# A change to a kernel

A Trainium2 kernel in Tile for eight cores. Each change is traced through the code before it is run; then its result is given, and at the end why.

## The inputs

From the reference program:

~~~python
D_MODEL = 1024
BATCH = 1
SEQ = 2048
DEPTH = 1
CTX_LEN = 256
GRID_W = 64
HG_HEADS = 8
HG_HEAD_DIM = 128
HG_WIDTH = HG_HEADS * HG_HEAD_DIM
CONV_GROUPS = 8
CONV_WIDTH = 1024
CONV_K = 3
MIX_WIDTH = HG_WIDTH + CONV_WIDTH
HG_COLS = 5 * HG_WIDTH
CONV_COLS = 4 * CONV_WIDTH
IN_COLS = HG_COLS + CONV_COLS
CHUNK = 64
EPS = 1e-6
kernel_name = 'hymba_hgrn2_shortconv_prefix_dit'
_drawn_inputs = setup_float32
def setup_float32(seed: int = 0) -> dict:
    key = jax.random.key(0)
    ks = jax.random.split(key, 13)
    f32 = jnp.float32
    x = jax.random.normal(ks[0], (BATCH, SEQ, D_MODEL), f32)
    c = jax.random.normal(ks[1], (BATCH, D_MODEL), f32)
    ctx = jax.random.normal(ks[2], (BATCH, CTX_LEN, D_MODEL), f32)
    c_ctx = jax.random.normal(ks[3], (D_MODEL,), f32)
    norm_w = 1.0 + 0.02 * jax.random.normal(ks[4], (DEPTH, D_MODEL), f32)
    w_ada = 0.5 * D_MODEL ** -0.5 * jax.random.normal(ks[5], (DEPTH, D_MODEL, 3 * D_MODEL), f32)
    b_ada = 0.02 * jax.random.normal(ks[6], (DEPTH, 3 * D_MODEL), f32)
    w_in = D_MODEL ** -0.5 * jax.random.normal(ks[7], (DEPTH, D_MODEL, IN_COLS), f32)
    hg_lb_logits = 0.1 * jax.random.normal(ks[8], (2, DEPTH + 1, HG_WIDTH), f32)
    hg_onorm_w = 1.0 + 0.02 * jax.random.normal(ks[9], (DEPTH, HG_HEAD_DIM), f32)
    conv_w = CONV_K ** -0.5 * jax.random.normal(ks[10], (DEPTH, CONV_K, CONV_WIDTH), f32)
    w_out = MIX_WIDTH ** -0.5 * jax.random.normal(ks[11], (DEPTH, MIX_WIDTH, D_MODEL), f32)
    final_norm_w = 1.0 + 0.02 * jax.random.normal(ks[12], (D_MODEL,), f32)
    return {'x': x, 'c': c, 'ctx': ctx, 'c_ctx': c_ctx, 'norm_w': norm_w, 'w_ada': w_ada,
            'b_ada': b_ada, 'w_in': w_in, 'hg_lb_logits': hg_lb_logits, 'hg_onorm_w': hg_onorm_w,
            'conv_w': conv_w, 'w_out': w_out, 'final_norm_w': final_norm_w}
def setup_float32(seed=0):
    import zlib
    import numpy as np
    out = dict(_drawn_inputs(seed))
    spreads = {}
    factors = {'ctx': 64.0,
     'c_ctx': 64.0,
     'norm_w': 6.53,
     'b_ada': 2.905,
     'hg_lb_logits': 33.684,
     'hg_onorm_w': 64.0,
     'final_norm_w': 8.357}
    for name, (base, spread) in spreads.items():
        noise = np.random.default_rng([zlib.crc32(name.encode()), seed]).standard_normal(out[name].shape)
        drawn = base * np.exp(spread * noise) if base else spread * noise
        out[name] = __import__('jax').numpy.asarray(drawn.astype(out[name].dtype))
    for name, factor in factors.items():
        out[name] = (out[name] * factor).astype(out[name].dtype)
    return out
def setup_inputs():
    return {k: jnp.asarray(v).astype(jnp.bfloat16) for k, v in setup_float32(0).items()}
~~~

## The kernel

This version passes the check below. Parts that the changes do not touch are left out, as marked.

~~~python
from concourse import mybir
import concourse.bass as bass
from concourse.masks import make_identity
from concourse.libnrt import (
    PhysicalAddress,
    get_dma_mask_from_physical,
    logical_to_physical_core_id,
)
BF = mybir.dt.bfloat16
F32 = mybir.dt.float32
I32 = mybir.dt.int32
U16 = mybir.dt.uint16
A = mybir.AluOpType
AF = mybir.ActivationFunctionType
EPS = 1e-6
MESH = ("core_a", "core_b", "hbm")
GROUPS = [list(range(8))]
def input_shard_spec():
    return {
        "w_ada": (None, None, MESH),
        "b_ada": (None, MESH),
# ... lines 22 to 24 left out
def kernel(tc, ins, outs):
    nc = tc.nc
    out = outs[0]
    V, G, S, PE, SY = nc.vector, nc.gpsimd, nc.scalar, nc.tensor, nc.sync
    pid = SY.partition_id()
    with (
        tc.sbuf_pool(name="cst", bufs=1) as cst,
        tc.sbuf_pool(name="wk", bufs=1) as wk,
        tc.psum_pool(name="psum", bufs=2) as pp,
    ):
# ... lines 35 to 47 stand in the diff
        G.dma_start(out=rows[15:16, :], in_=ins["hg_onorm_w"][:, :])
        xo = [cst.tile([128, 1024], BF, name=f"xo{h}") for h in range(2)]
        xc = cst.tile([32, 1024], BF, name="xc", tag="xc")
        for h in range(2):
            for gg in range(2):
                SY.dma_start(out=xo[h][64 * gg:64 * gg + 64, :],
                             in_=ins["x"][0, bass.ds(pid * 64 + 512 * (2 * h + gg), 64), :])
        SY.dma_start(out=xc[:], in_=ins["ctx"][0, bass.ds(pid * 32, 32), :])
# ... lines 56 to 69 stand in the diff
        V.memset(ones[:], 1.0)
        mhalf = cst.tile([128, 4], F32, name="mhalf")
        V.memset(mhalf[:], -0.5)
        ip = cst.tile([128, 32], I32, name="ip")
        it = cst.tile([128, 32], I32, name="it")
        G.iota(ip[:], pattern=[[0, 32]], base=0, channel_multiplier=1)
        G.iota(it[:], pattern=[[1, 32]], base=0, channel_multiplier=0)
        V.tensor_scalar(out=ip[:], in0=ip[:], scalar1=31, scalar2=None, op0=A.bitwise_and)
        V.tensor_tensor(out=ip[:], in0=ip[:], in1=it[:], op=A.bitwise_xor)
        masks = cst.tile([128, 5, 32], U16, name="masks")
        for l in range(5):
# ... lines 81 to 113 stand in the diff
            x = (xo + [xc])[h]
            S.activation(out=junk[0:n, :], in_=x[:], func=AF.Square, accum_out=ssq[0:n, h:h + 1])
            sl = slice(h, h + 1)
            G.tensor_scalar(out=rr[0:n, sl], in0=ssq[0:n, sl], scalar1=1.0 / 1024, scalar2=EPS, op0=A.mult, op1=A.add)
            G.tensor_tensor(out=rr[0:n, sl], in0=rr[0:n, sl], in1=mhalf[0:n, 0:1], op=A.pow)
            dg = wk.tile([128, 128], BF, name="dg", tag="dg", bufs=2)
            V.tensor_scalar(out=dg[0:n, 0:n], in0=ident[0:n, 0:n], scalar1=rr[0:n, sl], scalar2=None, op0=A.mult)
            pts = []
            for b in range(2):
                pt = bank("pj" if h == 0 else "cj" if h == 1 else "tp", f"pt{h}b{b}")
                for k in range(4):
                    PE.matmul(pt[:, k * n:(k + 1) * n], lhsT=x[:, (4 * b + k) * 128:(4 * b + k + 1) * 128],
                              rhs=dg[0:n, 0:n], start=True, stop=True)
                pts.append(pt)
            return pts
        def evac(h, pts):
            n, v = (128, 0) if h < 2 else (32, 1)
            for k in range(8):
                i = pts[k // 4][:, (k % 4) * n:(k % 4 + 1) * n]
                if h < 2:
                    i = i.rearrange("p (g t) -> p g t", g=2)
                    o = hs[h][:, k]
                else:
                    o = hs[h][:, k, :]
                if k < 4:
                    V.tensor_scalar(out=o, in0=i, scalar1=gs[:, v, k:k + 1],
                                    scalar2=sh[:, v, k:k + 1], op0=A.mult, op1=A.add)
                else:
# ... lines 142 to 150 stand in the diff
            n = NCH[h]
            T.append([cst.tile([128, 2, 128 >> l, n], F32, name=f"T{h}{l}", tag=f"T{n}_{l}", bufs=2 if l == 7 else 1) for l in range(8)])
            th.append([T[h][0][:, d] for d in range(2)])
            T16.append([cst.tile([128, 2, 128 >> l, n], BF, name=f"Tb{h}{l}", tag=f"Tb{n}_{l}") for l in range(7)])
            K.append(cst.tile([128, 2, 128, n], BF, name=f"K{h}"))
            VT.append(cst.tile([128, n, 128], BF, name=f"VT{h}"))
            if h < 2:
                Q.append(cst.tile([128, 2, 128, n], BF, name=f"Q{h}"))
                q.append(cst.tile([128, 128, n], BF, name=f"q{h}", tag="q", bufs=2))
        def place(g):
            return (g // 2, 4 * (g % 2), 4) if g < 4 else (2, 0, 2)
        pend, ready = [], []
        def block(tag, name, steps, evac):
            while sum(t == tag for t, _, _ in pend) > 1:
                flush(1)
            ps = bank(tag, name)
            for u in steps(ps):
                u()
                yield
            pend.append((tag, name, lambda: evac(ps)))
        def flush(n=None):
            for _ in range(len(pend) if n is None else n):
                _, name, ev = pend.pop(0)
                ev()
                ready.append(name)
        def cols_of(j, g):
            n = 512 if g < 4 else 256
            def steps(ps):
                return [lambda k=k: PE.matmul(ps[:, 0:n], lhsT=W[j][:, k, :], rhs=hT[g][:, k, :],
                                              start=(k == 0), stop=(k == 7)) for k in range(8)]
            return steps
        def zblock(g, d):
            h, c0, n = place(g)
            def evac(ps):
                f = th[h][d][:, :, c0:c0 + n]
                S.activation(out=f.rearrange("p t c -> p c t"),
                             in_=ps[:, 0:128 * n].rearrange("p (c t) -> p c t", t=128), func=AF.Tanh, scale=0.5)
                S.activation(out=f, in_=f, func=AF.Identity, scale=fb[:, d:d + 1], bias=fa[:, d:d + 1])
            return block("pj", f"z{g}{d}", cols_of(2 + d, g), evac)
        def qblock(g):
            h, c0, n = place(g)
            def evac(ps):
                S.activation(out=q[h][:, :, c0:c0 + n].rearrange("p t c -> p c t"),
                             in_=ps[:].rearrange("p (c t) -> p c t", t=128), func=AF.Copy)
            return block("pj", f"q{g}", cols_of(0, g), evac)
        def vblock(g):
            h, c0, n = place(g)
            def steps(ps):
                def unit(i, k0):
                    for k in range(k0, k0 + 4):
                        PE.matmul(ps[:, i * 128:(i + 1) * 128], lhsT=hT[g][:, k, 128 * i:128 * i + 128],
                                  rhs=W[1][:, k, :], start=(k == 0), stop=(k == 7))
                return [lambda i=i, k0=k0: unit(i, k0) for i in range(n) for k0 in (0, 4)]
            def evac(ps):
                S.activation(out=VT[h][:, c0:c0 + n, :].rearrange("p c v -> p (c v)"), in_=ps[:, 0:128 * n], func=AF.Copy)
            return block("pj", f"v{g}", steps, evac)
# ... lines 207 to 217 stand in the diff
            n, c = NCH[h], 1 << l
            x = arr[:, :, :, :].rearrange("p m (b e i) c -> p m b e i c", e=2, i=c)
            t = T16[h][l][:].rearrange("p d (b e) c -> p d b e c", e=2)
            dT, dA = d
            nb = 64 >> l
            a = x[:, dA, :, e]
            return V.tensor_tensor(out=a, in0=a,
                            in1=t[:, dT, :, 1 - e, :].unsqueeze(2).broadcast_to([128, nb, c, n]), op=A.mult)
# ... lines 226 to 231 left out
        def interleaved(arr, l, j, ch):
            c = 1 << l
            full = arr[:]
            pstride = full.ap[0][0]
            off = full.offset + (32 * j) * 8 + ch
            return bass.AP(full.tensor, off, [[pstride, 128], [2 * c * 8, 16 // c], [128 * 8 + c * 8, 2], [8, c]])
# ... lines 238 to 244 stand in the diff
                            [[full.ap[0][0], 128], [2 * c * 8, 64 // c], [128 * 8 + c * 8, 2], [1, 8 * c]]))
            return x
        At = []
        def intra(h, nf):
            At.append(cst.tile([128, 8, 128], BF, name=f"At{h}"))
            at = At[h]
            D = wk.tile([128, 8, 32], BF, name="D", tag="D", bufs=2)
            kd = cst.tile([128, 128, 8], BF, name="kd", tag="xc")
            V.tensor_tensor(out=kd[:], in0=K[h][:, 0], in1=K[h][:, 1], op=A.add)
            ps = bank("lv", f"lvd{h}")
            for ch in range(8):
                for j in range(4):
                    b = slice(32 * j, 32 * j + 32)
# ... lines 258 to 264 stand in the diff
            for l in range(5):
                flush()
                fill(nf)
                ps = bank("lv", f"lv{l}h{h}")
                for ch in range(8):
                    for j in range(4):
                        PE.matmul(ps[32 * j:32 * j + 32, 32 * ch:32 * ch + 32], lhsT=x[:, 32 * j:32 * j + 32, ch],
                                  rhs=interleaved(Q[h], l, j, ch), start=True, stop=True, tile_position=(0, 32 * j))
                V.copy_predicated(out=D[:], mask=masks[:, l, :].unsqueeze(1).broadcast_to([128, 8, 32]),
                                  data=ps[:, 0:256].rearrange("p (c t) -> p c t", t=32))
# ... lines 275 to 281 stand in the diff
                b = slice(32 * j, 32 * j + 32)
                V.tensor_copy(out=at[b, :, b], in_=D[b, :, :])
            flush()
            fill(nf)
            ps = bank("lv", f"lv5h{h}")
            for ch in range(8):
                for j in range(4):
                    b = slice(32 * j, 32 * j + 32)
                    o = slice(32 * (j ^ 1), 32 * (j ^ 1) + 32)
                    PE.matmul(ps[b, 32 * ch:32 * ch + 32], lhsT=K[h][:, j & 1, b, ch], rhs=Q[h][:, (j & 1) ^ 1, o, ch],
                              start=True, stop=True, tile_position=(0, 32 * j))
            for j in range(4):
                b = slice(32 * j, 32 * j + 32)
                o = slice(32 * (j ^ 1), 32 * (j ^ 1) + 32)
                S.activation(out=at[b, :, o], in_=ps[b, 0:256].rearrange("p (c t) -> p c t", t=32), func=AF.Copy)
            update(h, 5)
            yield 5
            flush()
            fill(nf)
            ps = bank("lv", f"lv6h{h}")
            for ch in range(8):
                for j in range(4):
                    b = slice(32 * j, 32 * j + 32)
                    e = j // 2
                    o = slice(64 * (1 - e), 64 * (1 - e) + 64)
                    PE.matmul(ps[b, 64 * ch:64 * ch + 64], lhsT=K[h][:, e, b, ch], rhs=Q[h][:, 1 - e, o, ch],
                              start=True, stop=True, tile_position=(0, 32 * j))
            for e in range(2):
                b = slice(64 * e, 64 * e + 64)
                o = slice(64 * (1 - e), 64 * (1 - e) + 64)
# ... lines 312 to 315 left out
        def ktrans(h):
            n = NCH[h]
            for d in range(2):
                ps = bank("tp", f"kt{h}{d}", BF, 1024)
                for ch in range(n):
                    PE.transpose(ps[:, ch * 128:(ch + 1) * 128], K[h][:, d, :, ch], ident[:])
                S.activation(out=KT[h][:, d].rearrange("p c k -> p (c k)"), in_=ps[:, 0:128 * n], func=AF.Copy)
# ... lines 323 to 326 left out
        def ubank(d, chunks):
            ps = bank(("tp", "pj")[d], f"u{d}c{chunks[0]}")
            for i, c in enumerate(chunks):
                h, ch = (2, c - 16) if c >= 16 else (c // 8, c % 8)
                PE.matmul(ps[:, 128 * i:128 * i + 128], lhsT=KT[h][:, d, ch, :], rhs=VT[h][:, ch, :], start=True, stop=True)
            return ps
        def decay(d, c):
            h, ch = (2, c - 16) if c >= 16 else (c // 8, c % 8)
            return T[h][7][:, d, 0, ch:ch + 1]
        def ctx_states():
            for d in range(2):
# ... lines 338 to 340 left out
                V.scalar_tensor_tensor(out=state(d, 0 if d == 0 else 15), in0=sctx[:, d, :], scalar=decay(d, order[1]),
                                       in1=ps[:, 128:256], op0=A.mult, op1=A.add)
        def chain(plan):
            banks = [ubank(d, ch) for d, ch in plan]
            for i in range(4):
                for (d, ch), ps in zip(plan, banks):
                    c = ch[i]
                    nx = c + 1 if d == 0 else c - 1
# ... lines 349 to 359 stand in the diff
            h, c0 = g // 2, 4 * (g % 2)
            po = bank("lv" if g >= 2 else "pj", f"po{g}")
            for i in range(4):
                ch, c = c0 + i, 4 * g + i
                o = po[:, i * 128:(i + 1) * 128]
                PE.matmul(o, lhsT=VT[h][:, ch, :], rhs=At[h][:, ch, :], start=True, stop=False)
                PE.matmul(o, lhsT=state(0, c), rhs=Q[h][:, 1, :, ch], start=False, stop=False)
                PE.matmul(o, lhsT=state(1, c), rhs=Q[h][:, 0, :, ch], start=False, stop=True)
            yield
            sq = wk.tile([128, 512], BF, name="sq", tag="sq", bufs=2)
            S.activation(out=sq[:], in_=po[:], func=AF.Square)
            p2 = bank("tp", f"pss{g}")
            for i in range(4):
                PE.matmul(p2[:, i:i + 1], lhsT=sq[:, 128 * i:128 * i + 128], rhs=ones[:, 0:1], start=True, stop=True)
            r4 = wk.tile([128, 4], F32, name="r4", tag="r4", bufs=2)
            V.tensor_scalar(out=r4[:], in0=p2[:, 0:4], scalar1=1.0 / 128, scalar2=EPS, op0=A.mult, op1=A.add)
            G.tensor_tensor(out=r4[:], in0=r4[:], in1=mhalf[:], op=A.pow)
            yield
            pr = bank("tp", f"pr{g}")
            d4 = wk.tile([128, 4, 128], BF, name="d4", tag="d4", bufs=1)
            for i in range(4):
                V.tensor_scalar(out=d4[:, i, :], in0=ident[:], scalar1=r4[:, i:i + 1], scalar2=None, op0=A.mult)
            PE.matmul(pr[:], lhsT=ones[:], rhs=d4[:].rearrange("p i t -> p (i t)"), start=True, stop=True)
            yield
            rs_ = wk.tile([128, 512], BF, name="rs_", tag="sq", bufs=2)
            S.activation(out=rs_[:], in_=pr[:], func=AF.Copy)
            y1 = wk.tile([128, 512], BF, name="y1", tag="y1", bufs=1)
            V.scalar_tensor_tensor(out=y1[:], in0=po[:], scalar=cols[:, 31:32], in1=rs_[:], op0=A.mult, op1=A.mult)
            V.tensor_tensor(out=slot(yhg, g), in0=byrank(y1[:]), in1=byrank(sg[g][:]), op=A.mult)
# ... lines 389 to 392 left out
        def conv(g):
            cg = wk.tile([128, 512], BF, name="cg", tag="cg", bufs=2)
            sl = wk.tile([128, 512], BF, name="sl", tag="sl", bufs=2)
            u = up[g % 2]
            a = [wk.tile([128, 8, 64], BF, name=f"cva{t}", tag=f"cva{t}", bufs=1) for t in range(3)]
            def e_cg(ps):
                S.activation(out=cg[:], in_=ps[:], func=AF.Copy)
            def e_h(ps):
                V.tensor_tensor(out=u[:, :, 1:65], in0=ps[:].rearrange("p (r w) -> p r w", w=64),
                                in1=cg[:].rearrange("p (r w) -> p r w", w=64), op=A.mult)
                for t in range(3):
                    V.tensor_scalar(out=a[t][:], in0=u[:, :, t:t + 64], scalar1=cols[:, 28 + t:29 + t], scalar2=None, op0=A.mult)
                V.tensor_tensor(out=a[0][:], in0=a[0][:], in1=a[1][:], op=A.add)
                V.tensor_tensor(out=a[0][:], in0=a[0][:], in1=a[2][:], op=A.add)
            def e_gate(ps):
                S.activation(out=sl[:], in_=ps[:], func=AF.Silu)
            def e_bg(ps):
# ... lines 410 to 436 stand in the diff
        for v in range(2):
            V.scalar_tensor_tensor(out=gs[:, v, :], in0=adav[:, v, 8:16], scalar=1.0,
                                   in1=cols[:, 16:24], op0=A.add, op1=A.mult)
            V.tensor_copy(out=sh[:, v, :], in_=adav[:, v, 0:8])
        fa = cst.tile([128, 2], F32, name="fa")
        fb = cst.tile([128, 2], F32, name="fb")
        dl = cst.tile([128, 2], F32, name="dl")
        lg = cols[:, 24:28].rearrange("p (a b) -> p a b", b=2)
        V.tensor_tensor(out=dl[:], in0=lg[:, :, 0], in1=lg[:, :, 1], op=A.subtract)
        S.activation(out=dl[:], in_=dl[:], func=AF.Tanh, scale=0.5)
        V.tensor_scalar(out=fb[:], in0=dl[:], scalar1=-0.25, scalar2=0.25, op0=A.mult, op1=A.add)
        V.tensor_scalar(out=fa[:], in0=dl[:], scalar1=0.25, scalar2=0.75, op0=A.mult, op1=A.add)
        evac(0, p0)
# ... lines 450 to 470 stand in the diff
        order.__enter__()
        arrive(0, i0)
        arrive(1, i1)
        def work():
            for g in (0, 1):
                for d in range(2):
# ... lines 477 to 494 stand in the diff
                yield from conv(g)
        stream = work()
        def fill(n):
            for _ in range(n):
                next(stream, None)
        def until(name):
            while name not in ready:
                if not any(nm == name for _, nm, _ in pend):
# ... lines 503 to 511 stand in the diff
        arrive(3, i3)
        arrive(4, i4)
        started = False
        for l in intra(0, 6):
# ... lines 516 to 528 stand in the diff
        pg = bank("tp", "pg")
# ... lines 530 to 580 stand in the diff
            gens = list(gens)
            while gens:
                for it in list(gens):
                    if next(it, "end") == "end":
# ... lines 585 to 645 stand in the diff
~~~

## The check

Each version is built for the chip and then run in the instruction-level simulator with its race detector on. The run must end, and the outputs must be finite and agree with the reference within bounds. A version can fail by a data race, a semaphore race, a deadlock, NaN or inf, wrong values, a read of memory that it has not written, or a refusal by the build. The simulator fills memory that was never written with NaN and refuses most reads of bytes that still belong to an earlier tile. Tile gives a tile its slot at its first write; tiles of one tag take their slots in the order in which the code first writes them, while other ready work may be reordered; a deadlock over slots is found when the kernel is built.

## Change 1, to the kernel above

~~~diff
--- before.py
+++ after.py
@@ -35,13 +35,13 @@
         def bank(tag, name, dt=F32, n=512):
             return pp.tile([128, n], dt, name=name, tag=tag)
         S.preload_act_table_set("silu_and_others")
-        crow = cst.tile([16, 128], BF, name="crow")
-        rows = cst.tile([19, 128], BF, name="rows")
+        crow = cst.tile([19, 128], BF, name="crow")
+        rows = cst.tile([16, 128], BF, name="rows")
         S.dma_start(out=crow[0:8, :], in_=ins["c"][0].rearrange("(k p) -> k p", p=128))
         SY.dma_start(out=crow[8:16, :], in_=ins["c_ctx"][:].rearrange("(k p) -> k p", p=128))
         wada = cst.tile([128, 8, 384], BF, name="wada", tag="ycv0")
         S.dma_start(out=wada[:], in_=ins["w_ada"][0].rearrange("(k p) c -> p k c", p=128))
-        SY.dma_start(out=rows[16:19, :], in_=ins["b_ada"][0].rearrange("(k p) -> k p", p=128))
+        SY.dma_start(out=crow[16:19, :], in_=ins["b_ada"][0].rearrange("(k p) -> k p", p=128))
         G.dma_start(out=rows[0:8, :], in_=ins["norm_w"][0].rearrange("(k p) -> k p", p=128))
         G.dma_start(out=rows[8:12, :], in_=ins["hg_lb_logits"][:, :, :].rearrange("a b p -> (a b) p"))
         G.dma_start(out=rows[12:15, :], in_=ins["conv_w"][0])
@@ -56,14 +56,12 @@
         W = [cst.tile([128, 8, 128], BF, name=f"W{j}", tag=f"W{j}") for j in range(9)]
         wv = ins["w_in"][0].rearrange("(k p) (j c) -> p j k c", p=128, j=9)
         wo = [None] + [cst.tile([128, 4, 1024], BF, name=f"wo{q_}") for q_ in range(1, 4)]
-        wos = cst.tile([128, 3, 4, 128], BF, name="wos", tag="KT8", bufs=2)
-        wos0 = cst.tile([128, 4, 128], BF, name="wos0")
+        wos = cst.tile([128, 4, 4, 128], BF, name="wos", tag="ycv0")
         woc = ins["w_out"][0].rearrange("(q k p) c -> p q k c", p=128, k=4)
         def load_w(j, after=None):
             if after is not None:
                 V.tensor_copy(out=W[j][0:1, 0, 0:1], in_=after)
             return SY.dma_start(out=W[j][:], in_=wv[:, j, :, bass.ds(pid * 128, 128)])
-        load_w(2)
         ident = cst.tile([128, 128], BF, name="ident")
         make_identity(nc, ident[:])
         ones = cst.tile([128, 128], BF, name="ones")
@@ -81,33 +79,41 @@
             V.tensor_scalar(out=masks[:, l, :], in0=ip[:], scalar1=float(1 << l), scalar2=None, op0=A.is_ge)
         startup = tc.manual_schedule(engines={mybir.EngineType.PE, mybir.EngineType.Activation, mybir.EngineType.DVE})
         startup.__enter__()
+        warm = bank("lv", "warm")
+        def keep_warm(n, rhs):
+            for _ in range(n):
+                PE.matmul(warm[:, 0:128], lhsT=ones[:], rhs=rhs, start=True, stop=True)
         pc0 = bank("tp", "pc0", BF, 1024)
-        PE.transpose(pc0[:, 0:16], crow[:, :], ident[0:16, 0:16])
+        PE.transpose(pc0[:, 0:19], crow[:, :], ident[0:19, 0:19])
         sc = cst.tile([128, 2, 8], BF, name="sc")
         S.activation(out=sc[:].rearrange("p a k -> p (a k)"), in_=pc0[:, 0:16], func=AF.Silu)
+        cols = cst.tile([128, 35], F32, name="cols")
+        V.tensor_copy(out=cols[:, 32:35], in_=pc0[:, 16:19])
+        keep_warm(10, ones[:])
         pada = bank("tp", "pada")
         for b in range(3):
             for k in range(8):
                 PE.matmul(pada[:, 2 * b:2 * b + 2], lhsT=wada[:, k, b * 128:(b + 1) * 128],
                           rhs=sc[:, :, k], start=(k == 0), stop=(k == 7))
-        pcol = bank("lv", "pcol", BF, 1024)
-        PE.transpose(pcol[:, 0:19], rows[:, :], ident[0:19, 0:19])
-        cols = cst.tile([128, 35], F32, name="cols")
-        V.tensor_copy(out=cols[:, 16:35], in_=pcol[:, 0:19])
         ada1 = cst.tile([128, 3, 2], F32, name="ada1")
         ada = cst.tile([128, 8, 6], F32, name="ada")
         V.tensor_tensor(out=ada1[:], in0=pada[:, 0:6].rearrange("p (b v) -> p b v", b=3),
                         in1=cols[:, 32:35].unsqueeze(2).broadcast_to([128, 3, 2]), op=A.add)
+        pcol = bank("lv", "pcol", BF, 1024)
+        PE.transpose(pcol[:, 0:16], rows[:, :], ident[0:16, 0:16])
+        V.tensor_copy(out=cols[:, 16:32], in_=pcol[:, 0:16])
+        keep_warm(16, ones[:])
+        load_w(2, ada1[0:1, 0, 0:1])
         load_w(3, ada1[0:1, 0, 0:1])
         hT = [cst.tile([128, 8, 512 if g < 4 else 256], BF, name=f"hT{g}", tag=f"hT{g}") for g in range(5)]
-        acc = tc.collective(replica_groups=GROUPS, shared_outs=[ada[:]] + [t[:] for t in hT + wo[1:]], sems=9)
+        acc = tc.collective(replica_groups=GROUPS, shared_outs=[ada[:]] + [t[:] for t in hT + wo[1:]], sems=10)
         cc = acc.__enter__()
         inc = cc.remote_dma_broadcast_einops(
             ada[:], ada1[:].rearrange("p b v -> p (b v)"), remote_sem=cc.sems[5], repeat="R p f -> S p R f")
         cc.wait_inc(cc.sems[5], inc, acquire=[ada[:]])
         ssq = cst.tile([128, 3], F32, name="ssq")
         rr = cst.tile([128, 3], F32, name="rr")
-        junk = cst.tile([128, 1024], BF, name="junk")
+        junk = cst.tile([128, 1024], BF, name="junk", tag="X0")
         hs = [cst.tile([128, 8, 2, 64], BF, name=f"hs{h}", tag=f"hs{h}") for h in range(2)] + [cst.tile([128, 8, 32], BF, name="hs2")]
         def stats(h):
             n = 128 if h < 2 else 32
@@ -142,9 +148,17 @@
                     S.activation(out=o, in_=i, func=AF.Identity, scale=gs[:, v, k:k + 1], bias=sh[:, v, k:k + 1])
         def share(g):
             src = hs[g // 2][:, :, g % 2, :] if g < 4 else hs[2][:]
+            if g == 0:
+                return [cc.remote_dma_broadcast_einops(hT[0][:, 4 * i:4 * i + 4], src[:, 4 * i:4 * i + 4],
+                                                       remote_sem=cc.sems[(0, 9)[i]], repeat="R p k t -> S p k (R t)")
+                        for i in range(2)]
             return cc.remote_dma_broadcast_einops(hT[g][:], src, remote_sem=cc.sems[g], repeat="R p k t -> S p k (R t)")
         def arrive(g, inc):
-            cc.wait_inc(cc.sems[g], inc, acquire=[hT[g][:]])
+            if g == 0:
+                for i in range(2):
+                    cc.wait_inc(cc.sems[(0, 9)[i]], inc[i], acquire=[hT[0][:, 4 * i:4 * i + 4]])
+            else:
+                cc.wait_inc(cc.sems[g], inc, acquire=[hT[g][:]])
         NCH = (8, 8, 2)
         th, T, T16, K, Q, q, VT = [], [], [], [], [], [], []
         for h in range(3):
@@ -207,11 +221,13 @@
         def kprep(h):
             for d in range(2):
                 V.tensor_scalar(out=K[h][:, d], in0=th[h][d], scalar1=-1.0, scalar2=1.0, op0=A.mult, op1=A.add)
-        def tree(h):
+        def tree(h, eng=None):
             for l in range(7):
                 src = T[h][l][:].rearrange("p d (b e) c -> p (d b) e c", e=2)
                 G.tensor_tensor(out=T[h][l + 1][:].rearrange("p d b c -> p (d b) c"),
                                 in0=src[:, :, 0, :], in1=src[:, :, 1, :], op=A.mult)
+                if eng is not None and l < 6:
+                    eng.tensor_copy(out=T16[h][l + 1][:], in_=T[h][l + 1][:])
         def cast(h, l):
             S.activation(out=T16[h][l][:], in_=T[h][l][:], func=AF.Copy)
         def scale_blocks(h, l, arr, d, e):
@@ -238,7 +254,7 @@
         def merged(arr, l):
             c = 1 << l
             full = arr[:]
-            x = cst.tile([128, 128, 8], BF, name="X", tag=f"hs{l % 2}")
+            x = cst.tile([128, 128, 8], BF, name="X", tag=f"X{l % 2}")
             S.activation(
                 out=x[:].rearrange("p (b e i) c -> p b e (i c)", e=2, i=c), func=AF.Copy,
                 in_=bass.AP(full.tensor, full.offset,
@@ -258,7 +274,8 @@
                     PE.matmul(ps[b, 32 * ch:32 * ch + 32], lhsT=kd[:, b, ch], rhs=q[h][:, b, ch],
                               start=True, stop=True, tile_position=(0, 32 * j))
             x = merged(K[h], 0)
-            cast(h, 1)
+            if h == 0:
+                cast(h, 1)
             S.activation(out=D[:].rearrange("p c t -> p (c t)"), in_=ps[:, 0:256], func=AF.Copy)
             V.tensor_tensor(out=Q[h][:, 1], in0=q[h][:], in1=T16[h][0][:, 0], op=A.mult)
             V.tensor_tensor(out=Q[h][:, 0], in0=q[h][:], in1=T16[h][0][:, 1], op=A.mult)
@@ -275,7 +292,7 @@
                 update(h, l)
                 if l < 4:
                     x = merged(K[h], l + 1)
-                if l < 5:
+                if h == 0 and l < 5:
                     cast(h, l + 2)
                 yield l
             for j in range(4):
@@ -349,11 +366,11 @@
                     if 0 <= nx <= 15:
                         V.scalar_tensor_tensor(out=state(d, nx), in0=state(d, c), scalar=decay(d, c),
                                                in1=ps[:, 128 * i:128 * i + 128], op0=A.mult, op1=A.add)
-        yhg = [cst.tile([128, 8, 128], BF, name=f"yhg{h}") for h in range(2)]
-        ycv = [cst.tile([128, 8, 128], BF, name=f"ycv{h}", tag=f"ycv{h}") for h in range(2)]
+        yhg = [cst.tile([128, 8, 64], BF, name=f"yhg{g}") for g in range(4)]
+        ycv = [cst.tile([128, 8, 64], BF, name=f"ycv{g}", tag="ycv0" if g == 2 else f"ycv{g}") for g in range(4)]
         sg = [cst.tile([128, 512], BF, name=f"sg{g}", tag=f"sg{g}") for g in range(4)]
         def slot(y, g):
-            return y[g // 2][:, :, 64 * (g % 2):64 * (g % 2) + 64]
+            return y[g][:]
         def byrank(a):
             return a.rearrange("p (r i) -> p r i", i=64)
         def outputs(g):
@@ -410,27 +427,24 @@
                 bv = wk.tile([128, 512], BF, name="bv", tag="bv", bufs=2)
                 V.tensor_tensor(out=bv[:], in0=ps[:], in1=a[0][:].rearrange("p r w -> p (r w)"), op=A.mult)
                 V.tensor_tensor(out=slot(ycv, g), in0=byrank(bv[:]), in1=byrank(sl[:]), op=A.mult)
-                if g % 2:
-                    send(1, g // 2)
+                send(1, g)
             for j, ev in ((7, e_cg), (5, e_h), (8, e_gate), (6, e_bg)):
                 yield from block("cj", f"c{j}g{g}", cols_of(j, g), ev)
         def gate(g):
             def evac(ps):
                 S.activation(out=sg[g][:], in_=ps[:], func=AF.Silu)
             return block("cj", f"g{g}", cols_of(4, g), evac)
-        yar = [[cst.tile([128, 8, 128], BF, name=f"yar{b}{h}", tag=f"W{2 * b + h}") for h in range(2)] for b in range(2)]
-        def send(b, h):
-            incs[b, h] = ycc.remote_dma_broadcast_einops(yar[b][h][:], (yhg, ycv)[b][h][:], remote_sem=ycc.sems[2 * b + h],
+        yart = [[cst.tile([128, 2, 8, 64], BF, name=f"yar{b}{h}", tag=f"W{2 * b + h}") for h in range(2)] for b in range(2)]
+        yar = [[yart[b][g // 2][:, g % 2] for g in range(4)] for b in range(2)]
+        incs = {}
+        def send(b, g):
+            incs[b, g] = ycc.remote_dma_broadcast_einops(yar[b][g][:], (yhg, ycv)[b][g][:], remote_sem=ycc.sems[4 * b + g],
                                                          rearrange="R p S f -> S p R f")
-        def recv(b, h):
-            ycc.wait_inc(ycc.sems[2 * b + h], incs[b, h], acquire=[yar[b][h][:]])
-        incs = {}
+        def recv(b, g):
+            ycc.wait_inc(ycc.sems[4 * b + g], incs[b, g], acquire=[yar[b][g][:]])
         p0 = stats(0)
         p1 = stats(1)
-        p2 = stats(2)
-        warm = bank("lv", "warm")
-        for _ in range(10):
-            PE.matmul(warm[:, 0:128], lhsT=ones[:], rhs=ones[:], start=True, stop=True)
+        keep_warm(10, ones[:])
         adav = ada[:].rearrange("p r (b v) -> p v (r b)", v=2)
         gs = cst.tile([128, 2, 8], F32, name="gs")
         sh = cst.tile([128, 2, 8], F32, name="sh")
@@ -450,21 +464,23 @@
         i0, i1 = share(0), share(1)
         load_w(0, hs[0][0:1, 7, 0, 0:1])
         load_w(1, hs[0][0:1, 7, 0, 0:1])
-        for _ in range(36):
-            PE.matmul(warm[:, 0:128], lhsT=ones[:], rhs=hs[0][:, 7].rearrange("p g t -> p (g t)"), start=True, stop=True)
+        keep_warm(16, hs[0][:, 7].rearrange("p g t -> p (g t)"))
         evac(1, p1)
+        p2 = stats(2)
         evac(2, p2)
         i2, i3, i4 = share(2), share(3), share(4)
         startup.__exit__(None, None, None)
         for j in (4, 7, 5, 8, 6):
             wl = load_w(j, hs[2][0:1, 7, 0:1])
         fnw = cst.tile([128, 1024], BF, name="fnw")
-        V.tensor_copy(out=wos0[0:1, 0, 0:1], in_=hs[2][0:1, 7, 0:1])
         V.tensor_copy(out=wos[0:1, 0, 0, 0:1], in_=hs[2][0:1, 7, 0:1])
         for q_ in range(4):
-            SY.dma_start(out=wos[:, q_ - 1] if q_ else wos0[:], in_=woc[:, q_, :, bass.ds(pid * 128, 128)])
+            SY.dma_start(out=wos[:, q_], in_=woc[:, q_, :, bass.ds(pid * 128, 128)])
+        fnw = cst.tile([128, 512], BF, name="fnw")
         with tc.issue_after(wl.ins):
-          SY.dma_start(out=fnw[:], in_=ins["final_norm_w"][:].unsqueeze(0).broadcast_to([128, 1024]))
+            for c in range(2):
+                SY.dma_start(out=fnw[64 * c:64 * c + 64, :],
+                             in_=ins["final_norm_w"][512 * c:512 * c + 512].unsqueeze(0).broadcast_to([64, 512]))
         gcol = cst.tile([128, 1], F32, name="gcol")
         SY.dma_start(out=gcol[:], in_=ada[:].rearrange("p r f -> p (r f)")[:, bass.ds(pid * 2 + 32, 1)])
         order = tc.manual_schedule(engines={mybir.EngineType.PE, mybir.EngineType.Activation, mybir.EngineType.Pool})
@@ -477,18 +493,15 @@
                     yield from zblock(g, d)
             for g in (0, 1):
                 yield from qblock(g)
-            for g in (0, 1):
-                yield from vblock(g)
             for g in (2, 3):
                 for d in range(2):
                     yield from zblock(g, d)
             for g in (2, 3):
                 yield from qblock(g)
-            for g in (2, 3):
-                yield from vblock(g)
             for d in range(2):
                 yield from zblock(4, d)
-            yield from vblock(4)
+            for g in (0, 1, 4, 2, 3):
+                yield from vblock(g)
             for g in (2, 3, 0, 1):
                 yield from gate(g)
             for g in (2, 3, 0, 1):
@@ -503,9 +516,57 @@
                     next(stream, None)
                 else:
                     flush()
+        pcs, fos = {}, {}
+        def pair(ps, lhsT, rhs, start, stop):
+            for c in range(2):
+                PE.matmul(ps[64 * c:64 * c + 64, :], lhsT=lhsT, rhs=rhs(slice(512 * c, 512 * c + 512)),
+                          start=start, stop=stop, tile_position=(0, 64 * c))
+        def opart(g, b):
+            h, gg = g // 2, g % 2
+            first = g not in pcs
+            if first:
+                pcs[g] = bank("lv" if h else "cj", f"pc{g}")
+                pair(pcs[g], ident[:, 64 * gg:64 * gg + 64], lambda cs: xo[h][:, cs], True, False)
+                yield
+            for r in range(8):
+                pair(pcs[g], yar[b][g][:, r, :], lambda cs: wo[2 * b + r // 4][:, r % 4, cs], False, r == 7 and not first)
+                yield
+        def square(g):
+            s2 = fos[g] = wk.tile([128, 2], F32, name="s2", tag="s2", bufs=2)
+            S.activation(out=junk2[:], in_=pcs[g][:], func=AF.Square, accum_out=s2[:, 0:1])
+        def finish(g):
+            s2 = fos[g]
+            pq = bank("tp", f"pq{g}")
+            PE.matmul(pq[:, 0:1], lhsT=fold[:], rhs=s2[:, 0:1], start=True, stop=True)
+            V.tensor_scalar(out=s2[:, 1:2], in0=pq[:, 0:1], scalar1=1.0 / 1024, scalar2=EPS, op0=A.mult, op1=A.add)
+            G.tensor_tensor(out=s2[:, 1:2], in0=s2[:, 1:2], in1=mhalf[:, 0:1], op=A.pow)
+            fos[g] = cst.tile([128, 512], BF, name=f"fo{g}", tag=f"sg{g}")
+            V.scalar_tensor_tensor(out=fos[g][:], in0=pcs[g][:], scalar=s2[:, 1:2], in1=fnw[:], op0=A.mult, op1=A.mult)
+        def collect(g):
+            r_ = fcc.sems[g]
+            for arm in tc.SwitchCoreId([mybir.EngineType.Pool], n=128):
+                r = arm.logical % 8
+                base = arm.logical - r
+                t = logical_to_physical_core_id(base)
+                pa = PhysicalAddress.from_phys(t)
+                m = get_dma_mask_from_physical(int(arm) % 128, t)
+                fcc.remote_dma(fin[g][:, r, :], fos[g][:], remote_sem=r_, pid=pa.pnc, routing_id=pa.rid,
+                               dma_engine_mask=m)
+                if r == 0:
+                    tot = sum(bin(get_dma_mask_from_physical(logical_to_physical_core_id(base + s), t)).count("1")
+                              for s in range(8))
+                    fcc.wait_inc(r_, tot, acquire=[fin[g][:]])
+            with tc.If(pid == 0):
+                for c in range(2):
+                    SY.dma_start(out=out[0, 512 * g:512 * g + 512, 512 * c:512 * c + 512].rearrange("(r i) c -> i r c", i=64),
+                                 in_=fin[g][64 * c:64 * c + 64, :, :])
+        def drive(it, n=None):
+            k = 0
+            while (n is None or k < n) and next(it, "end") != "end":
+                k += 1
         until("z11")
+        cast(0, 0)
         kprep(0)
-        cast(0, 0)
         tree(0)
         until("q1")
         arrive(2, i2)
@@ -516,13 +577,10 @@
             if not started and "z31" in ready:
                 started = True
                 kprep(1)
-                tree(1)
-        until("z31")
-        if not started:
-            kprep(1)
-            tree(1)
+                cast(1, 0)
+                tree(1, G)
         until("q3")
-        cast(1, 0)
+        assert started
         dgf = wk.tile([128, 128], BF, name="dgf")
         V.tensor_scalar(out=dgf[:], in0=ident[:], scalar1=gcol[:, 0:1], scalar2=None, op0=A.mult)
         gbc = cst.tile([128, 128], BF, name="gbc")
@@ -530,51 +588,47 @@
         PE.matmul(pg[:, 0:128], lhsT=ones[:], rhs=dgf[:], start=True, stop=True)
         S.activation(out=gbc[:], in_=pg[:, 0:128], func=AF.Copy)
         wo[0] = cst.tile([128, 4, 1024], BF, name="wo0", tag="T8_0")
-        ctx_done = False
         for l in intra(1, 6):
             if l == 0:
                 V.tensor_tensor(out=wos[:].rearrange("p q k c -> p (q k) c"), in0=wos[:].rearrange("p q k c -> p (q k) c"),
-                                in1=gbc[:].unsqueeze(1).broadcast_to([128, 12, 128]), op=A.mult)
-                V.tensor_tensor(out=wos0[:], in0=wos0[:], in1=gbc[:].unsqueeze(1).broadcast_to([128, 4, 128]), op=A.mult)
-            if not ctx_done and "v4" in ready:
-                ctx_done = True
+                                in1=gbc[:].unsqueeze(1).broadcast_to([128, 16, 128]), op=A.mult)
+            if l == 1:
+                ktrans(0)
+                iw = [cc.remote_dma_broadcast_einops(wo[q_][:], wos[:, q_], remote_sem=cc.sems[5 + q_],
+                                                     repeat="R p k c -> S p k (R c)") for q_ in (1, 2, 3)]
+                until("z41")
                 kprep(2)
-                tree(2)
-                iw = [cc.remote_dma_broadcast_einops(wo[q_][:], wos[:, q_ - 1], remote_sem=cc.sems[5 + q_],
-                                                     repeat="R p k c -> S p k (R c)") for q_ in (1, 2, 3)]
+                tree(2, G)
+                cast(2, 0)
                 for q_ in (1, 2, 3):
                     cc.wait_inc(cc.sems[5 + q_], iw[q_ - 1], acquire=[wo[q_][:]])
                 acc.__exit__(None, None, None)
-                ybl = tc.collective(replica_groups=GROUPS, shared_outs=[t[:] for y in yar for t in y] + [wo[0][:]], sems=5)
+                ybl = tc.collective(replica_groups=GROUPS, shared_outs=[t[:] for y in yart for t in y] + [wo[0][:]], sems=9)
                 ycc = ybl.__enter__()
-                iw0 = ycc.remote_dma_broadcast_einops(wo[0][:], wos0[:], remote_sem=ycc.sems[4], repeat="R p k c -> S p k (R c)")
-                ycc.wait_inc(ycc.sems[4], iw0, acquire=[wo[0][:]])
-        assert ctx_done
+                iw0 = ycc.remote_dma_broadcast_einops(wo[0][:], wos[:, 0], remote_sem=ycc.sems[8], repeat="R p k c -> S p k (R c)")
+                ycc.wait_inc(ycc.sems[8], iw0, acquire=[wo[0][:]])
         for l in range(7):
-            cast(2, l) if l < 7 else None
             update(2, l)
         flush()
-        fill(8)
-        ktrans(0)
-        flush()
-        fill(6)
-        ktrans(2)
-        flush()
-        fill(6)
+        fill(4)
         ktrans(1)
         flush()
         fill(4)
+        ktrans(2)
+        flush()
+        until("v3")
+        fill(4)
         ctx_states()
-        chain([(0, (0, 1, 2, 3))])
-        flush()
-        fill(4)
-        chain([(0, (4, 5, 6, 7))])
-        flush()
-        fill(4)
-        chain([(1, (15, 14, 13, 12)), (0, (8, 9, 10, 11))])
+        chain([(1, (15, 14, 13, 12)), (0, (0, 1, 2, 3))])
         flush()
         fill(6)
-        chain([(1, (11, 10, 9, 8)), (0, (12, 13, 14, 15))])
+        chain([(1, (11, 10, 9, 8)), (0, (4, 5, 6, 7))])
+        flush()
+        fill(6)
+        chain([(0, (8, 9, 10, 11)), (1, (7, 6, 5, 4))])
+        flush()
+        fill(6)
+        chain([(0, (12, 13, 14, 15)), (1, (3, 2, 1, 0))])
         flush()
         fill(6)
         def run(gens, nf):
@@ -585,61 +639,35 @@
                         gens.remove(it)
                 flush()
                 fill(nf)
-        run([outputs(2), outputs(3)], 6)
+        until("g1")
+        run([outputs(2), outputs(3)], 8)
+        send(0, 2)
+        send(0, 3)
+        run([outputs(0), outputs(1)], 8)
+        send(0, 0)
         send(0, 1)
-        chain([(1, (7, 6, 5, 4))])
-        flush()
-        fill(4)
-        chain([(1, (3, 2, 1, 0))])
-        flush()
-        fill(6)
-        run([outputs(1), outputs(0)], 6)
-        send(0, 0)
         until("c6g1")
-        for b, h in ((1, 1), (0, 1), (0, 0), (1, 0)):
-            recv(b, h)
+        fold = cst.tile([128, 128], F32, name="fold", tag="X0")
+        junk2 = cst.tile([128, 512], BF, name="junk2", tag="X1")
+        for c in range(2):
+            V.tensor_copy(out=fold[:, 64 * c:64 * c + 64], in_=ident[:, 0:64])
+            V.tensor_tensor(out=fold[:, 64 * c:64 * c + 64], in0=fold[:, 64 * c:64 * c + 64], in1=ident[:, 64:128], op=A.add)
+        for b, g in ((0, 2), (1, 2), (0, 3), (1, 3), (0, 0), (0, 1), (1, 0), (1, 1)):
+            recv(b, g)
         ybl.__exit__(None, None, None)
-        fin = [[cst.tile([128, 8, 512], BF, name=f"fin{h}{c}", tag=f"hT{2 * h + c}") for c in range(2)] for h in range(2)]
-        with tc.collective(replica_groups=GROUPS, shared_outs=[fin[h][c][:] for h in range(2) for c in range(2)], sems=4) as fcc:
-            for h in (1, 0):
-                pc = [bank("cj" if h else "tp", f"pc{h}{c}") for c in range(2)]
-                s2 = wk.tile([128, 4], F32, name="s2", tag="s2", bufs=2)
-                for b in ((1, 0) if h else (0, 1)):
-                    for c in range(2):
-                        cs = slice(512 * c, 512 * c + 512)
-                        if b == h:
-                            PE.matmul(pc[c][:], lhsT=ident[:], rhs=xo[h][:, cs], start=True, stop=False)
-                        for r in range(8):
-                            PE.matmul(pc[c][:], lhsT=yar[b][h][:, r, :], rhs=wo[2 * b + r // 4][:, r % 4, cs],
-                                      start=False, stop=(b != h and r == 7))
-                for c in range(2):
-                    S.activation(out=junk[:, 512 * c:512 * c + 512], in_=pc[c][:], func=AF.Square, accum_out=s2[:, c:c + 1])
-                    if c == 0:
-                        V.tensor_scalar(out=s2[:, 2:3], in0=s2[:, 0:1], scalar1=1.0 / 1024, scalar2=EPS, op0=A.mult, op1=A.add)
-                V.tensor_scalar(out=s2[:, 3:4], in0=s2[:, 1:2], scalar1=1.0 / 1024, scalar2=s2[:, 2:3], op0=A.mult, op1=A.add)
-                G.tensor_tensor(out=s2[:, 3:4], in0=s2[:, 3:4], in1=mhalf[:, 0:1], op=A.pow)
-                for c in range(2):
-                    cs = slice(512 * c, 512 * c + 512)
-                    fo = cst.tile([128, 512], BF, name=f"fo{h}{c}", tag=f"sg{2 * h + c}")
-                    V.scalar_tensor_tensor(out=fo[:], in0=pc[c][:], scalar=s2[:, 3:4], in1=fnw[:, cs], op0=A.mult, op1=A.mult)
-                    r_ = fcc.sems[2 * h + c]
-                    for arm in tc.SwitchCoreId([mybir.EngineType.Pool], n=128):
-                        r = arm.logical % 8
-                        base = arm.logical - r
-                        t = logical_to_physical_core_id(base)
-                        pa = PhysicalAddress.from_phys(t)
-                        m = get_dma_mask_from_physical(int(arm) % 128, t)
-                        fcc.remote_dma(fin[h][c][:, r, :], fo[:], remote_sem=r_, pid=pa.pnc, routing_id=pa.rid,
-                                      dma_engine_mask=m)
-                        if r == 0 and c == 1:
-                            tot = sum(bin(get_dma_mask_from_physical(logical_to_physical_core_id(base + s), t)).count("1")
-                                      for s in range(8))
-                            for cc_ in range(2):
-                                fcc.wait_inc(fcc.sems[2 * h + cc_], tot, acquire=[fin[h][cc_][:]])
-                with tc.If(pid == 0):
-                    for c in range(2):
-                        for gg in range(2):
-                            SY.dma_start(out=out[0, 512 * (2 * h + gg):512 * (2 * h + gg) + 512,
-                                                 512 * c:512 * c + 512].rearrange("(r i) c -> i r c", i=64),
-                                         in_=fin[h][c][64 * gg:64 * gg + 64, :, :])
+        fin = [cst.tile([128, 8, 512], BF, name=f"fin{g}", tag=f"hT{g}") for g in range(4)]
+        with tc.collective(replica_groups=GROUPS, shared_outs=[t[:] for t in fin], sems=4) as fcc:
+            last = None
+            for g in (2, 3, 0, 1):
+                for b in (0, 1):
+                    it = opart(g, b)
+                    if b == 0 and last is not None:
+                        drive(it, 4)
+                        finish(last)
+                        collect(last)
+                    drive(it)
+                square(g)
+                last = g
+            finish(last)
+            collect(last)
         order.__exit__(None, None, None)
~~~

### Trace

1. Hunks in diff order.
- `crow` takes 19 partitions and `rows` 16; `b_ada` moves to `crow[16:19]`.
- `wos` becomes [128,4,4,128] on tag `ycv0`; `wos0` goes; `load_w(2)` moves later.
- `warm`/`keep_warm` move forward; `pc0` transposes 19 rows, `pcol` 16; `sems=10`; `junk` goes to tag X0.
- `share(0)`/`arrive(0)` split in two (sems 0 and 9).
- `tree` may also write T16 from Pool; `merged` uses X0/X1; casts in `intra` only for h 0.
- `yhg`, `ycv` become four tiles each; `yart` keeps W0..W3; eight send semaphores.
- `stats(2)` comes later; `fnw` is [128,512] in halves; v blocks move behind z4.
- New tail: `opart`, `square`, `finish`, `collect`.
- The main flow opens `ybl` at l == 1 of `intra(1)`; the chains pair both directions.

2. Startup columns. `crow` rows 0:8, 8:16 and 16:19 all have a DMA; `rows` 0:8, 8:12, 12:15 and 15:16 likewise. `cols[:, 32:35]` comes from `pc0[:, 16:19]`, `cols[:, 16:32]` from `pcol`; hence norm at 16, logits at 24, conv at 28, onorm at 31, as the readers expect. The transpose has an odd count, 19. The Trainium skill's PSUM page says a 2-byte transpose writes pairs and zeroes the half-word after an odd last element. That is column 19, which nobody reads.

3. PSUM at startup. `lv` holds `warm` and `pcol`, two slots. `tp` holds `pc0`, `pada`, then `pt2b0`, `pt2b1`, whose predecessors' readers (`sc`, `cols`, `ada1`) are traced before them. ACT and DVE both read `pc0`; Tile serialises accesses of two engines to one bank of a tensor. Closed.

4. Tag `ycv0`: wada 6144 bytes, then wos 4096, then the ycv tiles of 1024. The first writes run wada, wos, ycv2 (conv order 2,3,0,1), ycv0. wos is last read by `iw0`, wada by the `pada` matmuls. ycv0 follows `send(1, 2)`, issued in the conv(2) evacuation before conv(0). No cycle.

5. Tags X0 and X1: `junk` 2048 bytes, X 2048, `fold` 512, `junk2` 1024. All three `stats` precede the first `merged`; `fold` and `junk2` follow the last one. Space: X adds 4096, junk and wos0 give back 3072, ycv1 plus ycv3 keep 2048 in all, `fnw` keeps at most 2048. Growth is about 1 KiB; the total cannot be formed. The first `fnw` tile is never written, so it takes no slot.

6. Does `assert started` hold? Each column block is 8 calls, and its evacuation is queued on the next call. `until("z11")` ends at call 33, `until("q1")` at 49. `intra(0, 6)` adds 6 per level: 55, 61, 67, 73, 79, 85. z31 ends at 80 and is queued at 81, so the flush of level 6 makes it ready. The final yield and `update(h, 6)` are in left-out lines; level 5's `yield 5` comes before that flush, so the assert needs that left-out yield.

7. T slots for h 1. T8_0: z2's evacuation follows `cast(0, 0)`, `kprep(0)` and `tree(0)` in the code. `tree(1, G)` writes T16 levels 1 to 6 and `cast(1, 0)` level 0. Removed casts 1 to 6 are thus all replaced; for h 2 the same at `tree(2, G)`, `cast(2, 0)`. Levels of `T[0]` were read by `cast(0, l)` earlier. `wo0` (8192 bytes) takes T8_0 after all readers of `T[1][0]`.

8. `ybl` opens at call about 113, after z41, while the v blocks (calls 112 to 148) still read `W[1]`. `yart[0][1]` has tag W1. Can this deadlock? If opening needs the slot, it waits for v3's matmuls on PE. Pool then holds `iw0` and its wait. Traced from there to v3: levels 2 to 6 on PE, copies on ACT, `update` on DVE, `ktrans`; T16 of h 1 and h 2 was produced by Pool before the opening. None of these reads a later Pool result, so PE reaches v3, W1 is released, and Pool goes on. Pool's next computation for others is the pow in `outputs`, later in the order. How the builder places the opening is not printed; the visible dependences form no cycle.

9. `ycc` names and semaphores. The first send, `send(0, 2)`, comes near call 213, after `ycc` exists. Semaphores 0..7 for `4 * b + g` and 8 for wo0 fit `sems=9`. cc uses 0..4, 5, 6..8 and 9, fitting 10. Each half of hT0 has its own semaphore and its own acquire.

10. `ktrans(0)` at l == 1 reads K[0] after all levels; KT8 no longer holds wos, so its two slots serve KT[0] and KT[1]. Chains: d 1 goes 15 to 0 and d 0 goes 0 to 15, in four calls each; KT[1], KT[2], v3 and v4 come before `ctx_states`. The outputs follow all states, and `until("g1")` makes every gate available. The storage of `state` is left out.

11. `opart`: `pair` writes partitions 0..63 and 64..127 of one bank. The skill's PSUM page has `first_mm` clear only the quadrants written, and lets different column tiles use one bank at once; row tile is 0 for both. `first` is true for b 0, giving start on the identity matmul and no stop; b 1 stops at r 7. Residual rows are `ident[:, 64*gg:...]`, tokens 64gg+i, matching the load of `xo`. Are the banks free? pc2 and pc3 take `lv` after po2 and po3; pc0 and pc1 take `cj` after `until("c6g1")`.

12. `finish`: `fold[p, m]` is 1 where p and m agree modulo 64, so `pq` adds both column halves for each token. It is an fp32 matmul with fp32 operands. The result over 1024 plus EPS, power -0.5, times `fnw` by half, is right. `fin[g][64c:...]` maps to columns 512c and rows 512g+64r+i, matching the token layout. Pool touches only SBUF here.

13. `collect`: one semaphore per g, waited on core 0 with the summed mask count, before the store. fin sits on hT{g}, whose last readers are conv matmuls. Removed combined wait for two halves becomes one wait per tile.

14. Weighing: no wrong index, missing writer or cycle was found. The riskiest access is `yart` on W1 opened before the v blocks; it closes because `tree(2, G)` and `cast(2, 0)` stand ahead of `ybl.__enter__()`, leaving PE, ACT and DVE independent of Pool until v3. A pass is expected, with deadlock there as the main remaining doubt.

Verdict before the run: it passes the check (chance of passing: 71 in 100).

### Result

The version failed with a data race.

~~~text
concourse.bass_interp.WorkerRaceCondition: Worker process crashed during simulation: 1 (exit code 1), 2 (exit code 1), 3 (exit code 1), 4 (exit code 1), 5 (exit code 1), 6 (exit code 1), 7 (exit code 1), 8 (exit code 1)
Worker 1 raised bass_rust.RaceCondition: Multi-core race on hT2_231: prior op issued by core 0, current op issued by core 0 (detected on core 0)
READ(hT2_231) without proper synchronization with prior op WRITE(hT2_231) that updates collective_2_88 to 2, but this READ only waited on collective_2_88 >= 0.
Prior Instruction I-445 :  PL RemoteDMABroadcastHostgenTriggerAnt wait:S[Activation_88]>=12 out=[dt.bfloat16@hT2_231_set:[[4096, 128], [1, 4096]]] in=[dt.bfloat16@hs1_243_set:[[1024, 128], [128, 8], [1, 64]]] contiguous_bytes=128 remote_sem=103 remote_sem_name=collective_2_88 local_sem_update=SyncUpdate(sync_type='semaphore', id=132, ant_name='DMAHOSTGEN1_88', update_mode='sem-add-imm', update_value=16, update_reg=None) src_stride_d=0 src_stride_i=262144 src_stride_j=256 dst_stride_s=128 dst_stride_i=262144 dst_stride_j=1024 dim_i=128 dim_j=8 dst_shared=False cce=0 cce_dtype=0 replica_group_si [cut]
Current Instruction I-549 :  PE Matmult wait:S[Activation_88]>=27 out=[dt.float32@z20_548_set:[[512, 128], [1, 512]]] in=[dt.bfloat16@hT2_231_set:[[4096, 128], [1, 512]], dt.bfloat16@W2_127_set:[[1024, 128], [1, 128]]] start_tensor_calc=True stop_tensor_calc=False tile_size=(128, 128) tile_position=(0, 0) ldweights=False  update:S[PE_88]++1 layer=timed_kernel
Prior Instruction Traceback:
File "kernel.py", line 471, in kernel
i2, i3, i4 = share(2), share(3), share(4)
File "kernel.py", line 155, in share
return cc.remote_dma_broadcast_einops(hT[g][:], src, remote_sem=cc.sems[g], repeat="R p k t -> S p k (R t)")
~~~

## Trying a fix

The message says that I-549, the first `z20` matmul on PE, reads `hT2` after waiting on `collective_2_88` only for 0. I-445, the broadcast from `share(2)`, raises it to 2. `block` yields after each matmul, and queues itself in `pend` only on the next call. With six blocks of 8 calls up to `q1`, call 49 queues `q1`, enters the next block and traces its first matmul. The change moved the v blocks back, so that block is `z20` on `hT[2]` instead of `v0` on `hT[0]`. `arrive(2, i2)` comes only after `until("q1")`, and its acquire binds later reads only. The announcement has to precede call 49. Swapping the two lines keeps the new block order. `hT[3]` and `hT[4]` are first read after their announcements.

~~~diff
--- before.py
+++ after.py
@@ -569,6 +569,6 @@
         kprep(0)
         tree(0)
+        arrive(2, i2)
         until("q1")
-        arrive(2, i2)
         arrive(3, i3)
         arrive(4, i4)
~~~

Every `z20` matmul now follows the announcement and waits for the full count of semaphore 2. The declaration holds no engine, and the wait falls behind the `q1` matmuls; the peers' sends were issued earlier, so no cycle arises. No tile, slot or space changes. The race stopped the run early, so later parts are unproved: `yart` on `W1` opened before the v blocks, the column-paired PSUM groups and `collect`. Those are the main doubt. Chance of passing: 77 in 100.

The patched version passed the check.

The pass confirms that declaring hT2's count before call 49 removes the race, and that the later parts hold in the same check; the patched version was not run on a chip. The patch cures the fault and gives up no part of the change. It only moves a declaration, so the `q1` matmuls need not wait for hT2. "`block` yields after each matmul" is false for the v blocks: there one `u()` is a `unit` of four matmuls.

## Why change 1 failed

The rule is that of `wait_inc` on eight cores, settled from the tools' source: by default it executes nothing and only declares that the semaphore will gain a count. Of this core's reads and writes of the acquired buffer, only those later in the code wait for it. Before the change `arrive(2, i2)` also stood after `until("q1")`, but the lookahead call went into v0, whose `hT[0]` had already been declared by `arrive(0, i0)`.

On a chip the harm is real (not run): nothing printed makes the matmul wait for the eight cores' pushes, and the Trainium skill's DMA page has data landed only at the full semaphore count. It could read stale bytes if a push is late.

The trace in hindsight. Step 6 went wrong by omission. It states that the evacuation "is queued on the next call" and that `until("q1")` ends at 49, but never asks what else call 49 does. Step 9 checked the acquires of hT0's halves but not whether the other `arrive` calls precede their readers in the reordered `work()`. Step 14 therefore named a deadlock as the main remaining doubt, and not a read traced before its count is declared. The patched version passed with `yart` on W1 still opened before the v blocks, so that doubt did not come true.

Three smaller errors: step 8 puts the v blocks at calls 112 to 148, but z41 holds 105 to 112, so they are 113 to 148. It also has Pool hold "`iw0` and its wait"; `wait_inc` by default holds no engine, and later accesses of the acquired buffer wait. And it has Pool produce all of T16 for h 1 and h 2, but level 0 comes from ACT, through `cast(1, 0)` and `cast(2, 0)`, as step 7 has it for h 1.

To carry over. When generator blocks that run one step ahead are reordered, find what the lookahead call reads and writes, and check that the `wait_inc` acquiring each such buffer is traced before that access.
